# Activation-table preload at the start of the feed-forward phases on the scalar engine

A Trainium2 kernel in raw Bass, reviewed for correctness before it was run.

## The reference

~~~python
import jax, jax.numpy as jnp
from jax import lax
import numpy as np
D_MODEL = 1024
BATCH = 1
SEQ = 256
DEPTH = 2
DEC_BATCH = 8
DEC_SEQ = 4
PAST_LEN = 2048
PAGE_SIZE = 128
N_AB_LAYERS = (DEPTH + 1) // 2
N_C_LAYERS = DEPTH // 2
H_A = 8
N_A = 64
C_A = H_A * N_A
W_LORA = 64
A_LORA = 64
G_LORA = 128
A_SHIFT_COLS = 3 * C_A + W_LORA + A_LORA + G_LORA
RWKV_GN_EPS = 64e-5
H_B = 4
DK_B = 128
DV_B = 128
C_B = H_B * DV_B
RET_CHUNK = 128
ROPE_THETA = 10000.0
RET_GN_EPS = 1e-5
AB_COLS = A_SHIFT_COLS + 2 * H_B * DK_B + 2 * C_B
H_C = 8
DK_C = 128
DV_C = 128
C_C = H_C * DV_C
CONV_W = 4
GDN_CHUNK = 64
N_QKV_C = 2 * H_C * DK_C + C_C
C_COLS = N_QKV_C + 2 * H_C + C_C
D_FF = 2816
LN_EPS = 1e-5
DEEPNORM_ALPHA = (2 * DEPTH) ** 0.25
DEEPNORM_BETA = (8 * DEPTH) ** -0.25
kernel_name = 'rwkv7_retnet_gdn_macaron_deepnorm_step'
def layer_norm(x, g, b):
    xf = x.astype(jnp.float32)
    xc = xf - jnp.mean(xf, -1, keepdims=True)
    var = jnp.mean(xc * xc, -1, keepdims=True)
    return xc * lax.rsqrt(var + LN_EPS) * g + b
def group_norm(x, g, b, eps):
    xf = x.astype(jnp.float32)
    xc = xf - jnp.mean(xf, -1, keepdims=True)
    var = jnp.mean(xc * xc, -1, keepdims=True)
    shp = x.shape[-2:]
    return xc * lax.rsqrt(var + eps) * g.reshape(shp) + b.reshape(shp)
def l2_normalize(x):
    xf = x.astype(jnp.float32)
    return xf * lax.rsqrt(jnp.maximum(jnp.sum(xf * xf, -1, keepdims=True), 1e-12))
def swiglu(x, wg, wu, wd):
    return (jax.nn.silu(x @ wg) * (x @ wu)) @ wd
def rotary(x, pos):
    half = x.shape[-1] // 2
    inv_freq = 1.0 / (ROPE_THETA ** jnp.linspace(0.0, 1.0, half, dtype=jnp.float32))
    ang = pos[:, None] * inv_freq[None, :]
    cos = jnp.cos(ang)[None, :, None, :]
    sin = jnp.sin(ang)[None, :, None, :]
    x1, x2 = x[..., :half], x[..., half:]
    return jnp.concatenate([x1 * cos - x2 * sin, x2 * cos + x1 * sin], -1)
def retention_log_gamma():
    return jnp.log(1.0 - jnp.exp2(-5.0 - jnp.arange(H_B, dtype=jnp.float32)))
def rwkv7_recurrence(r, decay, k, v, kk, a, S0):
    def step(S, inp):
        r_t, w_t, k_t, v_t, kk_t, a_t = inp
        sk = jnp.einsum('bhvk,bhk->bhv', S, kk_t)
        S = (S * w_t[:, :, None, :] - sk[..., None] * (kk_t * a_t)[:, :, None, :]
             + v_t[..., None] * k_t[:, :, None, :])
        return S, jnp.einsum('bhvk,bhk->bhv', S, r_t)
    xs = tuple(jnp.moveaxis(t.astype(jnp.float32), 1, 0) for t in (r, decay, k, v, kk, a))
    S, o = lax.scan(step, S0.astype(jnp.float32), xs)
    return jnp.moveaxis(o, 0, 1), S
def retention_chunked(q, k, v, S0):
    Bn, L, H, DK = q.shape
    DV = v.shape[-1]
    C = RET_CHUNK if L % RET_CHUNK == 0 else L
    n = L // C
    blk = lambda t: t.astype(jnp.float32).reshape(Bn, n, C, H, t.shape[-1]).transpose(1, 0, 3, 2, 4)
    q, k, v = blk(q), blk(k), blk(v)
    lg = retention_log_gamma()
    idx = jnp.arange(C, dtype=jnp.float32)
    rel = idx[:, None] - idx[None, :]
    causal = rel >= 0
    dmat = jnp.where(causal, jnp.exp(jnp.where(causal, rel, 0.0)[None] * lg[:, None, None]), 0.0)
    xi = jnp.exp((idx[None, :] + 1.0) * lg[:, None])[..., None]
    zeta = jnp.exp((C - 1.0 - idx[None, :]) * lg[:, None])[..., None]
    g_chunk = jnp.exp(C * lg)[:, None, None]
    inner = (jnp.einsum('nbhid,nbhjd->nbhij', q, k) * dmat) @ v
    kz = k * zeta
    def step(S, inp):
        q_c, kz_c, v_c = inp
        o = (q_c @ S) * xi
        S = g_chunk * S + jnp.swapaxes(kz_c, -1, -2) @ v_c
        return S, o
    S, cross = lax.scan(step, S0.astype(jnp.float32), (q, kz, v))
    o = (inner + cross).transpose(1, 0, 3, 2, 4).reshape(Bn, L, H, DV)
    return o, S
def gated_delta_chunked(q, k, v, g, beta, S0):
    Bn, L, H, DK = q.shape
    DV = v.shape[-1]
    C = GDN_CHUNK if L % GDN_CHUNK == 0 else L
    n = L // C
    blk4 = lambda t: t.astype(jnp.float32).reshape(Bn, n, C, H, t.shape[-1]).transpose(1, 0, 3, 2, 4)
    blk3 = lambda t: t.astype(jnp.float32).reshape(Bn, n, C, H).transpose(1, 0, 3, 2)
    q = blk4(q) * DK ** -0.5
    k, v = blk4(k), blk4(v)
    g, beta = blk3(g), blk3(beta)
    gc = jnp.cumsum(g, -1)
    idx = jnp.arange(C)
    incl = idx[:, None] >= idx[None, :]
    strict = idx[:, None] > idx[None, :]
    diff = gc[..., :, None] - gc[..., None, :]
    dmat = jnp.where(incl, jnp.exp(jnp.where(incl, diff, 0.0)), 0.0)
    kb = k * beta[..., None]
    A = jnp.where(strict, jnp.einsum('nbhid,nbhjd->nbhij', kb, k) * dmat, 0.0)
    eye = jnp.eye(C, dtype=jnp.float32)
    T = lax.linalg.triangular_solve(A + eye, jnp.broadcast_to(eye, A.shape),
                                    left_side=True, lower=True, unit_diagonal=True)
    u = T @ (v * beta[..., None])
    w = T @ (kb * jnp.exp(gc)[..., None])
    qk = jnp.einsum('nbhid,nbhjd->nbhij', q, k) * dmat
    qg = q * jnp.exp(gc)[..., None]
    kd = k * jnp.exp(gc[..., -1:] - gc)[..., None]
    g_last = jnp.exp(gc[..., -1])[..., None, None]
    def step(S, inp):
        u_c, w_c, qk_c, qg_c, kd_c, gl_c = inp
        v_new = u_c - w_c @ S
        o = qg_c @ S + qk_c @ v_new
        S = gl_c * S + jnp.swapaxes(kd_c, -1, -2) @ v_new
        return S, o
    S, o = lax.scan(step, S0.astype(jnp.float32), (u, w, qk, qg, kd, g_last))
    return o.transpose(1, 0, 3, 2, 4).reshape(Bn, L, H, DV), S
def ab_mixer(h, pos, shift_prev, S_rwkv0, S_ret0, p, i):
    Bn, L, _ = h.shape
    z = (h @ p['ab_w_in'][i]).astype(jnp.float32)
    za, zb = z[..., :A_SHIFT_COLS], z[..., A_SHIFT_COLS:]
    za_prev = jnp.concatenate([shift_prev.astype(jnp.float32)[:, None, :], za[:, :-1]], axis=1)
    zs = za + (za_prev - za) * p['rwkv_mu'][i]
    r, k, v, wd, ad, gd = jnp.split(
        zs, (C_A, 2 * C_A, 3 * C_A, 3 * C_A + W_LORA, 3 * C_A + W_LORA + A_LORA), axis=-1)
    w_log = -jax.nn.softplus(-(p['rwkv_w0'][i] + jnp.tanh(wd) @ p['rwkv_w2'][i])) - 0.5
    decay = jnp.exp(-jnp.exp(w_log))
    a = jax.nn.sigmoid(p['rwkv_a0'][i] + ad @ p['rwkv_a2'][i])
    gate = jax.nn.sigmoid(gd) @ p['rwkv_g2'][i]
    split_a = lambda t: t.reshape(Bn, L, H_A, N_A)
    kk = l2_normalize(split_a(k * p['rwkv_k_k'][i]))
    k = k * (1.0 + (a - 1.0) * p['rwkv_k_a'][i])
    r_h, k_h, v_h, a_h = split_a(r), split_a(k), split_a(v), split_a(a)
    o_a, S_rwkv = rwkv7_recurrence(r_h, split_a(decay), k_h, v_h, kk, a_h, S_rwkv0)
    o_a = (group_norm(o_a, p['rwkv_gn_g'][i], p['rwkv_gn_b'][i], RWKV_GN_EPS)
           + jnp.sum(r_h * k_h * p['rwkv_r_k'][i], -1, keepdims=True) * v_h)
    o_a = o_a.reshape(Bn, L, C_A) * gate
    qr, kr, vr, gr = jnp.split(zb, (H_B * DK_B, 2 * H_B * DK_B, 2 * H_B * DK_B + C_B), axis=-1)
    qr = rotary(qr.reshape(Bn, L, H_B, DK_B), pos)
    kr = rotary(kr.reshape(Bn, L, H_B, DK_B), pos) * DK_B ** -0.5
    o_b, S_ret = retention_chunked(qr, kr, vr.reshape(Bn, L, H_B, DV_B), S_ret0)
    o_b = group_norm(o_b, p['ret_gn_g'][i], p['ret_gn_b'][i], RET_GN_EPS).reshape(Bn, L, C_B) * jax.nn.silu(gr)
    out = jnp.concatenate([o_a, o_b], -1) @ p['ab_w_out'][i]
    return out, za[:, -1], S_rwkv, S_ret
def gdn_mixer(h, conv_prev, S0, p, i):
    Bn, L, _ = h.shape
    z = (h @ p['gdn_w_in'][i]).astype(jnp.float32)
    qkv, b_in, a_in, zg = jnp.split(z, (N_QKV_C, N_QKV_C + H_C, N_QKV_C + 2 * H_C), axis=-1)
    xp = jnp.concatenate([conv_prev.astype(jnp.float32), qkv], axis=1)
    cw = p['gdn_conv_w'][i]
    conv = xp[:, 0:L] * cw[0]
    for j in range(1, CONV_W):
        conv = conv + xp[:, j:j + L] * cw[j]
    qkv = jax.nn.silu(conv)
    q, k, v = jnp.split(qkv, (H_C * DK_C, 2 * H_C * DK_C), axis=-1)
    q = l2_normalize(q.reshape(Bn, L, H_C, DK_C))
    k = l2_normalize(k.reshape(Bn, L, H_C, DK_C))
    v = v.reshape(Bn, L, H_C, DV_C)
    beta = jax.nn.sigmoid(b_in)
    g = -jnp.exp(p['gdn_A_log'][i]) * jax.nn.softplus(a_in + p['gdn_dt_bias'][i])
    o, S = gated_delta_chunked(q, k, v, g, beta, S0)
    o = (o * lax.rsqrt(jnp.mean(o * o, -1, keepdims=True) + 1e-6) * p['gdn_norm_g'][i]
         * jax.nn.silu(zg.reshape(Bn, L, H_C, DV_C)))
    return o.reshape(Bn, L, C_C) @ p['gdn_w_out'][i], xp[:, L:], S
def trunk(x, pos0, states, p):
    st_shift, st_rwkv, st_ret, st_conv, st_gdn = states
    pos = pos0 + jnp.arange(x.shape[1], dtype=jnp.float32)
    new_shift, new_rwkv, new_ret, new_conv, new_gdn = [], [], [], [], []
    h = x
    for l in range(DEPTH):
        i = l // 2
        f = swiglu(h, p['ffn_w_gate'][l, 0], p['ffn_w_up'][l, 0], p['ffn_w_down'][l, 0])
        h = layer_norm(DEEPNORM_ALPHA * h + 0.5 * f, p['ln_g'][l, 0], p['ln_b'][l, 0])
        if l % 2 == 0:
            m, s_sh, s_rw, s_rt = ab_mixer(h, pos, st_shift[i], st_rwkv[i], st_ret[i], p, i)
            new_shift.append(s_sh)
            new_rwkv.append(s_rw)
            new_ret.append(s_rt)
        else:
            m, s_cv, s_gd = gdn_mixer(h, st_conv[i], st_gdn[i], p, i)
            new_conv.append(s_cv)
            new_gdn.append(s_gd)
        h = layer_norm(DEEPNORM_ALPHA * h + m, p['ln_g'][l, 1], p['ln_b'][l, 1])
        f = swiglu(h, p['ffn_w_gate'][l, 1], p['ffn_w_up'][l, 1], p['ffn_w_down'][l, 1])
        h = layer_norm(DEEPNORM_ALPHA * h + 0.5 * f, p['ln_g'][l, 2], p['ln_b'][l, 2])
    return h, (jnp.stack(new_shift), jnp.stack(new_rwkv), jnp.stack(new_ret),
               jnp.stack(new_conv), jnp.stack(new_gdn))
def setup_inputs(seed: int = 0) -> dict:
    key = jax.random.key(seed)
    ks = iter(jax.random.split(key, 40))
    f32 = jnp.float32
    nrm = lambda shape, scale: jax.random.normal(next(ks), shape, f32) * scale
    uni = lambda shape, lo, hi: jax.random.uniform(next(ks), shape, f32, lo, hi)
    d = {}
    d['x_prompt'] = nrm((BATCH, SEQ, D_MODEL), 1.0)
    d['x_sample'] = nrm((DEC_BATCH, DEC_SEQ, D_MODEL), 1.0)
    d['state_rwkv_shift'] = nrm((N_AB_LAYERS, DEC_BATCH, A_SHIFT_COLS), 1.0)
    d['state_rwkv'] = nrm((N_AB_LAYERS, DEC_BATCH, H_A, N_A, N_A), 0.3)
    d['state_ret'] = nrm((N_AB_LAYERS, DEC_BATCH, H_B, DK_B, DV_B), 0.3)
    d['state_gdn_conv'] = nrm((N_C_LAYERS, DEC_BATCH, CONV_W - 1, N_QKV_C), 1.0)
    d['state_gdn'] = nrm((N_C_LAYERS, DEC_BATCH, H_C, DK_C, DV_C), 0.3)
    d['ln_g'] = 1.0 + nrm((DEPTH, 3, D_MODEL), 0.02)
    d['ln_b'] = nrm((DEPTH, 3, D_MODEL), 0.02)
    d['ffn_w_gate'] = nrm((DEPTH, 2, D_MODEL, D_FF), D_MODEL ** -0.5)
    d['ffn_w_up'] = nrm((DEPTH, 2, D_MODEL, D_FF), D_MODEL ** -0.5)
    d['ffn_w_down'] = nrm((DEPTH, 2, D_FF, D_MODEL), D_FF ** -0.5 * DEEPNORM_BETA)
    d['ab_w_in'] = nrm((N_AB_LAYERS, D_MODEL, AB_COLS), D_MODEL ** -0.5)
    d['ab_w_out'] = nrm((N_AB_LAYERS, C_A + C_B, D_MODEL), (C_A + C_B) ** -0.5 * DEEPNORM_BETA)
    d['rwkv_mu'] = uni((N_AB_LAYERS, A_SHIFT_COLS), 0.0, 1.0)
    d['rwkv_w0'] = jnp.linspace(-5.0, 1.0, C_A, dtype=f32)[None, :] + nrm((N_AB_LAYERS, C_A), 0.1)
    d['rwkv_w2'] = nrm((N_AB_LAYERS, W_LORA, C_A), W_LORA ** -0.5 * 0.3)
    d['rwkv_a0'] = nrm((N_AB_LAYERS, C_A), 0.3)
    d['rwkv_a2'] = nrm((N_AB_LAYERS, A_LORA, C_A), A_LORA ** -0.5 * 0.3)
    d['rwkv_g2'] = nrm((N_AB_LAYERS, G_LORA, C_A), G_LORA ** -0.5)
    d['rwkv_k_k'] = 0.85 + nrm((N_AB_LAYERS, C_A), 0.05)
    d['rwkv_k_a'] = 1.0 + nrm((N_AB_LAYERS, C_A), 0.05)
    d['rwkv_r_k'] = nrm((N_AB_LAYERS, H_A, N_A), 0.1)
    d['rwkv_gn_g'] = 1.0 + nrm((N_AB_LAYERS, C_A), 0.02)
    d['rwkv_gn_b'] = nrm((N_AB_LAYERS, C_A), 0.02)
    d['ret_gn_g'] = 1.0 + nrm((N_AB_LAYERS, C_B), 0.02)
    d['ret_gn_b'] = nrm((N_AB_LAYERS, C_B), 0.02)
    d['gdn_w_in'] = nrm((N_C_LAYERS, D_MODEL, C_COLS), D_MODEL ** -0.5)
    d['gdn_conv_w'] = nrm((N_C_LAYERS, CONV_W, N_QKV_C), 0.5)
    d['gdn_A_log'] = jnp.log(uni((N_C_LAYERS, H_C), 1.0, 16.0))
    dt = jnp.exp(uni((N_C_LAYERS, H_C), float(np.log(1e-3)), float(np.log(1e-1))))
    d['gdn_dt_bias'] = dt + jnp.log(-jnp.expm1(-dt))
    d['gdn_norm_g'] = 1.0 + nrm((N_C_LAYERS, DV_C), 0.02)
    d['gdn_w_out'] = nrm((N_C_LAYERS, C_C, D_MODEL), C_C ** -0.5 * DEEPNORM_BETA)
    return d
def reference(x_prompt, x_sample, state_rwkv_shift, state_rwkv, state_ret, state_gdn_conv, state_gdn,
              ln_g, ln_b, ffn_w_gate, ffn_w_up, ffn_w_down, ab_w_in, ab_w_out, rwkv_mu, rwkv_w0,
              rwkv_w2, rwkv_a0, rwkv_a2, rwkv_g2, rwkv_k_k, rwkv_k_a, rwkv_r_k, rwkv_gn_g, rwkv_gn_b,
              ret_gn_g, ret_gn_b, gdn_w_in, gdn_conv_w, gdn_A_log, gdn_dt_bias, gdn_norm_g, gdn_w_out):
    p = dict(ln_g=ln_g, ln_b=ln_b, ffn_w_gate=ffn_w_gate, ffn_w_up=ffn_w_up, ffn_w_down=ffn_w_down,
             ab_w_in=ab_w_in, ab_w_out=ab_w_out, rwkv_mu=rwkv_mu, rwkv_w0=rwkv_w0, rwkv_w2=rwkv_w2,
             rwkv_a0=rwkv_a0, rwkv_a2=rwkv_a2, rwkv_g2=rwkv_g2, rwkv_k_k=rwkv_k_k, rwkv_k_a=rwkv_k_a,
             rwkv_r_k=rwkv_r_k, rwkv_gn_g=rwkv_gn_g, rwkv_gn_b=rwkv_gn_b, ret_gn_g=ret_gn_g,
             ret_gn_b=ret_gn_b, gdn_w_in=gdn_w_in, gdn_conv_w=gdn_conv_w, gdn_A_log=gdn_A_log,
             gdn_dt_bias=gdn_dt_bias, gdn_norm_g=gdn_norm_g, gdn_w_out=gdn_w_out)
    nb = x_prompt.shape[0]
    zeros = lambda shape: jnp.zeros(shape, jnp.float32)
    empty = (zeros((N_AB_LAYERS, nb, A_SHIFT_COLS)), zeros((N_AB_LAYERS, nb, H_A, N_A, N_A)),
             zeros((N_AB_LAYERS, nb, H_B, DK_B, DV_B)), zeros((N_C_LAYERS, nb, CONV_W - 1, N_QKV_C)),
             zeros((N_C_LAYERS, nb, H_C, DK_C, DV_C)))
    y_prompt, (p_shift, p_rwkv, p_ret, p_conv, p_gdn) = trunk(x_prompt, 0, empty, p)
    past = (state_rwkv_shift, state_rwkv, state_ret, state_gdn_conv, state_gdn)
    y_sample, (s_shift, s_rwkv, s_ret, s_conv, s_gdn) = trunk(x_sample, PAST_LEN, past, p)
    return (y_prompt, y_sample, p_shift, p_rwkv, p_ret, p_conv, p_gdn, s_shift, s_rwkv, s_ret, s_conv, s_gdn)
_drawn_inputs = setup_inputs
def setup_inputs(seed=0):
    import zlib
    import numpy as np
    out = dict(_drawn_inputs(seed))
    spreads = {}
    factors = {'rwkv_w2': 3.318,
     'rwkv_gn_g': 26.388,
     'rwkv_gn_b': 21.593,
     'ret_gn_g': 22.421,
     'ret_gn_b': 23.315,
     'gdn_norm_g': 75.516,
     'rwkv_r_k': 5.6}
    for name, (base, spread) in spreads.items():
        noise = np.random.default_rng([zlib.crc32(name.encode()), seed]).standard_normal(out[name].shape)
        drawn = base * np.exp(spread * noise) if base else spread * noise
        out[name] = __import__('jax').numpy.asarray(drawn.astype(out[name].dtype))
    for name, factor in factors.items():
        out[name] = (out[name] * factor).astype(out[name].dtype)
    return out
~~~

## The kernel before

This version passed the check below.

Parts that the change does not touch are left out, as marked.

~~~python
from contextlib import ExitStack
import numpy as np
import concourse.bass as bass
from concourse import mybir
F32 = mybir.dt.float32
F32R = mybir.dt.float32r
ALU = mybir.AluOpType
ACT = mybir.ActivationFunctionType
P = 128
D = 1024
DT = D // P
SEQ, DB, DS = 256, 8, 4
NS = DB * DS
T = SEQ + NS
F = 2816
FT = F // P
ALPHA = 4.0 ** 0.25
LN_EPS = 1e-5
RWKV_EPS = 64e-5
RET_EPS = 1e-5
CH = 64
LEVELS = 6
HA, HB, HC = 8, 4, 8
ZA, ZB = 14, 16
QKV = 24
PADW = 3 + SEQ + DB * 7
CONVW = PADW - 3
EM05 = float(np.exp(-0.5))
QSCALE = float(128.0 ** -0.5)
UW1 = 8 * P
UW2 = 11 * P
RAW, SPL = 4, 2
STAGES = []
# ... lines 34 to 40 left out
SPLIT_FIRST = ("conv", "gate", "za", "zb")
WRITTEN_OUT = ("za", "zb", "abo")
ZA_ORDER = [12, 13, 4, 5, 6, 7, 0, 1, 2, 3, 8, 9, 10, 11]
ZPW = 1 + SEQ + DB * 5
def layout_constants():
# ... lines 46 to 62 left out
    allc["scan"] = np.tile(np.where(first, 0.0, 1.0)[None], (P, 1))
    allc["selb"] = (s // DS == np.arange(DB)[None, :])
    allc["eps"] = np.tile(np.array([LN_EPS, 4 * LN_EPS, RWKV_EPS, RET_EPS, 1e-6, 1.0])[None], (P, 1))
# ... lines 66 to 73 left out
    pos = np.concatenate([np.arange(SEQ), np.tile(2048 + np.arange(DS), DB)]).astype(f)
    ang = (pos[None, :] * inv[:, None]).astype(f)
    ab["cos"] = np.tile(np.cos(ang.astype(np.float64)), (2, 1))
    ab["sin"] = np.tile(np.sin(ang.astype(np.float64)), (2, 1))
# ... lines 78 to 84 left out
    ab["xi"] = np.concatenate([np.tile(np.exp((np.arange(P) + 1.0) * lg[h])[None], (P, 1)) for h in range(HB)], 1)
    ab["xi4"] = np.concatenate([np.tile(np.exp((np.arange(NS) % 4 + 1.0) * lg[h])[None], (P, 1))
# ... lines 87 to 99 left out
GAMMA = [float(1.0 - 2.0 ** (-5.0 - h)) for h in range(HB)]
PCOLS = {}
# ... lines 102 to 107 left out
NPAR = _at
JOB_BANKS = 4
# ... lines 110 to 178 left out
JOBS = plan_jobs()
# ... lines 180 to 192 left out
TABLE, UNITS, _ = stage_table()
FIRST_UNIT = {}
# ... lines 195 to 207 left out
PHASES = ["ffn0", "norm0", "ab0", "norm1", "ffn1", "norm2", "ffn2", "norm3", "gdn0", "norm4", "ffn3", "norm5"]
PHASE_STAGES = {ph: ([f"up{ph[3]}", f"down{ph[3]}"] if ph[:3] == "ffn" else []) for ph in PHASES}
PHASE_STAGES["ab0"] = ["za", "zb", "abo"]
PHASE_STAGES["gdn0"] = ["ba", "qk", "v", "zg", "gdo"]
NORM_STAGE = {0: "down0", 1: "abo", 2: "down1", 3: "down2", 4: "gdo", 5: "down3"}
X_VERSION = {0: 1, 1: 3, 2: 4, 3: 5, 4: 7}
FFN_VERSION = {0: 0, 1: 3, 2: 4, 3: 7}
MIX_NAMES = {"blk", "id64", "rot", "cos", "sin", "rdec", "rdec4", "zeta", "zeta4", "xi", "xi4", "sel8"}
M_COLS = 25728
A_Z, A_KT, A_BATCH = 0, 0, 1152
A_A, A_CUM, A_EIN, A_EE = 4736, 5888, 7040, 8192
A_LD, A_KK, A_TB, A_GATE = 9344, 10496, 11648, 12800
A_NAT, A_XK, A_GT, A_H, A_S, A_PC, A_LC, A_SH = 13952, 18560, 21632, 22656, 23680, 24704, 24752, 24880
# ... lines 221 to 223 left out
G_C, G_ZG, G_RAW, G_ACC, G_CIN = 0, 6912, 9216, 16776, 17400
G_L2, G_SQ = 19200, 22528
G_XK, G_KD, G_GT, G_H, G_S, G_BATCH = 9216, 12288, 13824, 15872, 17920, 19456
G_COUT = 18000
def delta_kernel(nc, a):
    ctx = ExitStack()
    with ctx:
        def sb(name, cols, dt=F32):
            return ctx.enter_context(nc.sbuf_tensor(name, [P] + list(cols), dt))
        _sems = {}
        def sem(name):
            if name not in _sems:
                _sems[name] = ctx.enter_context(nc.semaphore(name))
# ... lines 237 to 241 left out
        with ExitStack() as region:
            xhi = region.enter_context(nc.sbuf_tensor("xhi", [P, DT, T], F32R))
            xlo = region.enter_context(nc.sbuf_tensor("xlo", [P, DT, T], F32R))
# ... lines 245 to 251 left out
        with ExitStack() as region:
            hhi = region.enter_context(nc.sbuf_tensor("hhi", [P, FT, T], F32R))
            hlo = region.enter_context(nc.sbuf_tensor("hlo", [P, FT, T], F32R))
            sg = region.enter_context(nc.sbuf_tensor("sg", [P, 2, T], F32))
            hb = region.enter_context(nc.sbuf_tensor("hb", [P, 2, T], F32))
        M = ctx.enter_context(nc.sbuf_tensor("M", [P, M_COLS], F32))
        r3 = r[:].rearrange("p (d t) -> p d t", d=DT)
        kr = r[:].rearrange("p (t x s) -> p t x s", t=4, x=2)
        gemm = [ctx.enter_context(nc.psum_tensor(f"gemm{i}", [P, 512], F32)) for i in range(4)]
        jobb = [ctx.enter_context(nc.psum_tensor(f"job{i}", [P, 512], F32)) for i in range(JOB_BANKS)]
# ... lines 262 to 320 left out
        AT = [m(A_BATCH + 4096 * s, 4, 512) for s in range(2)]
        TM = [m(A_BATCH + 4096 * s + 2048, 4, P) for s in range(2)]
        TT = [m(A_BATCH + 4096 * s + 2560, 4, P) for s in range(2)]
        YM = [m(A_BATCH + 4096 * s + 3072, 4, P) for s in range(2)]
        AM = [m(A_BATCH + 4096 * s + 3584, 4, P) for s in range(2)]
# ... lines 326 to 345 left out
        NROW = slice(0, NS)
# ... lines 347 to 717 left out
        def ab_scalar(act, env):
# ... lines 719 to 790 left out
            def between_zb(i, j, u0, use):
                k = 4 * i + j
                if k >= 12:
                    act.wait_ge(unit_done, u0 + k + 1)
                    nc.scalar.activation(b_z[:, k, :], gemm[j][:, 0:T], ACT.Silu).then_inc(bank_free[j], 1)
                if k == 1:
                    for t in range(4):
# ... lines 798 to 852 left out
        def ab_vector(dve, env):
            link = env["link"]
            V = nc.vector
# ... lines 856 to 1156 left out
        def ab_pool(pool, env):
            link = env["link"]
            G = nc.gpsimd
# ... lines 1160 to 1266 left out
        QROW = slice(32, 64)
# ... lines 1268 to 1278 left out
        TWO_HEADS = (0, 1)
# ... lines 1280 to 1476 left out
        def gdn_scalar(act, env):
# ... lines 1478 to 1488 left out
            def conv_out(k, slot):
                act.wait_ge(sem("conv"), k * 4 + 4)
                nc.scalar.activation(g_c[:, k, 0:SEQ], g_acc[:, slot, 0:SEQ], ACT.Silu)
                nc.scalar.activation(g_c[:, k, SEQ:T].rearrange("p (b s) -> p b s", s=DS), acc_sample(slot),
                                     ACT.Silu).then_inc(sem("conv_out"), 1)
            def conv_in(k0, behind):
                def consume(i, j, u0, use):
# ... lines 1496 to 1552 left out
            for s in range(2):
# ... lines 1554 to 1603 left out
                copy(key, g_c[:, 16 + 4 * s:20 + 4 * s, SEQ:T], jb(key, P).rearrange("p (h t) -> p h t", h=4))
            nc.scalar.activation(g_zg, g_zg, ACT.Silu).then_inc(sem("gated"), 1)
            act.wait_ge(*out(("dOS", 1, 3)))
            act.wait_ge(*out(("dsT", 1)))
# ... lines 1608 to 1625 left out
        def gdn_vector(dve, env):
            link = env["link"]
            V = nc.vector
# ... lines 1629 to 1845 left out
        def gdn_pool(pool, env):
            link = env["link"]
            G = nc.gpsimd
# ... lines 1849 to 1878 left out
                            pool.wait_ge(sem("g_t0"), 2 * s + j + 1)
                        G.tensor_tensor(g_am[j], g_lt[j], mask4(f"lev{l}", P), ALU.mult).then_inc(sem("g_masked"), 1)
                pool.wait_ge(sem("q_ke"), s + 1)
                link(G.memset(q_kq, 0.0))
                for b in range(DB):
                    G.tensor_copy(q_kq[:, :, 68 * b:68 * b + 4], q_tmp[:, :, 4 * b:4 * b + 4])
                    ins = G.tensor_copy(q_kq[:, :, 68 * b + 32:68 * b + 36], g_q[:, :, SEQ + 4 * b:SEQ + 4 * b + 4])
                ins.then_inc(sem("q_kb"), 1)
                pool.wait_ge(sem("q_dexp"), s + 1)
                G.tensor_tensor(q_dx, q_dx, bc(C("up4", NROW)[:, NS:2 * NS], 1, 4), ALU.mult)
                G.tensor_tensor(q_dy, q_dy, bc(C("low0", NROW)[:, 0:NS], 1, 4), ALU.mult).then_inc(sem("q_dmask"), 1)
                pool.wait_ge(*out(("dchain", s, 3)))
                pool.dma_start(a["gdn_p"][:, 4 * s:4 * s + 4, :], g_s[:, 2, :, :]).then_inc(sem("gdn_p_stored"), 16)
                pool.wait_ge(sem("q_t0"), s + 1)
                G.tensor_tensor(q_am, q_lt, bc(C("lev1", NROW)[:, 0:NS], 1, 4), ALU.mult)
                link(G.tensor_tensor(q_tt, q_lt, bc(C("lev0", NROW)[:, 0:NS], 1, 4), ALU.mult))
                G.tensor_tensor(q_tt, bc(C("ident", NROW)[:, 0:NS], 1, 4), q_tt,
                                ALU.subtract).then_inc(sem("q_masked"), 1)
                pool.wait_ge(*full(("dsX", s)))
                for h in range(4):
                    G.tensor_tensor(g_s0[h], g_s0[h], bc(g_egc[:, h, 4:12], 2, P), ALU.mult
                                    ).then_inc(sem("s0_scaled"), 1)
                for h in range(4):
                    for q in range(2):
                        pool.wait_ge(*out(("dsS", s, h, q)))
                    pool.dma_start(a["gdn_s"][:, 4 * s + h], g_s0[h]).then_inc(sem("gdn_s_stored"), 16)
                if s == 0:
                    pool.wait_ge(sem("gdn_s_stored"), 64)
                    states_in(1)
            pool.wait_ge(sem("gdn_s_stored"), 128)
            pool.wait_ge(sem("gdn_p_stored"), 32)
            low_parts(pool, G, 6, 1, lambda d: g_c[:, 16 + d, :])
        block = ctx.enter_context(nc.Block())
        phases = PHASES
        @block.sync
        def _(sp):
            for st in [s for ph in phases for s in PHASE_STAGES[ph]]:
                kind, n, u0, _ = TABLE[st]
                src, row, w = (a["w2"], W2_ROW[st], UW2) if kind == "down" else (a["w1"], W1_ROW[st], UW1)
                def load(i, j, u0=u0, src=src, row=row, w=w):
                    sp.wait_ge(lo_ready, i * 4 + (u0 + j - RAW + 1))
                    slot = (u0 + j) % RAW
                    sp.dma_start(raw[slot][:, 0:w], src[i * 4 + (row + j)]).then_inc(raw_in[slot], 16)
                if u0 == 0:
                    for j in range(4):
                        sp.dma_start(raw[j][:, 0:w], src[row + j]).then_inc(raw_in[j], 16)
                    with sp.Fori(1, n // 4) as i:
                        for j in range(4):
                            sp.wait_ge(lo_ready, i * 4 + (j - RAW + 1))
                            sp.dma_start(raw[j][:, 0:w], src[i * 4 + (row + j)]).then_inc(raw_in[j], 16)
                else:
                    units(sp, n, load)
            n = int(phases[-1][-1])
            for q in range(2):
                sp.wait_ge(sem("x_new"), DT * n + 4 * q + 4)
                sp.dma_start(a["y"][:, 4 * q:4 * q + 4, :], x[:, 4 * q:4 * q + 4, :]).then_inc(sem("y_stored"), 16)
            sp.wait_ge(sem("y_stored"), 32)
        def width(unit):
            return UW2 if FIRST_UNIT[unit][1] == "down" else UW1
        def last_unit():
            st = [s for ph in phases for s in PHASE_STAGES[ph]][-1]
            return TABLE[st][2] + TABLE[st][1]
        def next_width(u0, kind, i, j):
            if not isinstance(i, int):
                return UW2 if kind == "down" else UW1
            u = u0 + 4 * i + j + 2
            return width(u) if u < last_unit() else 0
        def split_hi(act, i, c, w):
            act.wait_ge(raw_in[c % RAW], (i + (c // 4 + 1)) * 16)
            if c >= SPL:
                act.wait_ge(unit_done, i * 4 + (c - SPL + 1))
            nc.scalar.activation(whi[c % SPL][:, 0:w], raw[c % RAW][:, 0:w], ACT.Copy).then_inc(hi_ready, 1)
        def split_lo(dve, i, c, w):
            dve.wait_ge(hi_ready, i * 4 + (c + 1))
            nc.vector.tensor_tensor(wlo[c % SPL][:, 0:w], raw[c % RAW][:, 0:w],
                                    whi[c % SPL][:, 0:w].bitcast(F32), ALU.subtract).then_inc(lo_ready, 1)
        @block.tensor
        def _(pe):
            at = [0]
            def start(key):
                assert JOBS[key] == at[0], (key, at[0])
                at[0] += 1
                wait_count(pe, *empty(key))
                return jobb[bank_of(key)]
            def stage(name, version, behind=None):
                kind, n, u0, use = TABLE[name]
                def body(i, j):
                    pe.wait_ge(lo_ready, i * 4 + (u0 + j + 1))
                    s = (u0 + j) % SPL
                    if kind == "down":
                        bank, parts, f0 = gemm[j - j % 2], 11, 11 * (j % 2)
                        hi, lo = hhi, hlo
                    else:
                        bank, parts, f0 = gemm[j], 8, 0
                        hi, lo = xhi, xlo
                    first_unit = isinstance(i, int) and i == 0 and j == 0
                    if kind == "down" and isinstance(i, int) and i == 0 and j < 2:
                        pe.wait_ge(hid_lo, FT * version + 11 * (j + 1))
                    if kind != "down" or j % 2 == 0:
                        wait_count(pe, bank_free[j], i + use[j])
                    for q in range(parts):
                        w = slice(q * P, (q + 1) * P)
                        first = q == 0 and f0 == 0
                        last = q == parts - 1 and (kind != "down" or j % 2 == 1)
                        if first_unit and kind != "down":
                            pe.wait_ge(x_hi, DT * version + q + 1)
                        pe.matmul(bank[:, 0:T], whi[s][:, w], hi[:, f0 + q, :], start=first, stop=False)
                        pe.matmul(bank[:, 0:T], wlo[s][:, w], hi[:, f0 + q, :], start=False, stop=False)
                        if first_unit and kind != "down":
                            pe.wait_ge(x_lo[q % 2], DT // 2 * version + q // 2 + 1)
                        mm = pe.matmul(bank[:, 0:T], whi[s][:, w], lo[:, f0 + q, :], start=False, stop=last)
                    mm.then_inc(unit_done, 1)
                    if behind:
                        behind(4 * i + j)
                units(pe, n, body, peel=True, loop=kind not in WRITTEN_OUT)
            def norm(n):
                pe.wait_ge(sem("const_in"), 64)
                bank = start(("mean", n))
                pe.wait_ge(sem("summed"), n + 1)
                pe.matmul(bank[:, 0:T], C("mean"), xsum[:], start=True, stop=False)
                stage_read(pe, NORM_STAGE[n])
                pe.matmul(bank[:, 0:T], C("mean"), r3[:, DT - 1, :], start=False, stop=True
                          ).then_inc(filled[bank_of(("mean", n))], 1)
                bank = start(("var", n))
                for d in range(DT):
                    pe.wait_ge(sem("squared"), DT * n + d + 1)
                    mm = pe.matmul(bank[:, 0:T], C("mean"), x[:, d, :], start=(d == 0), stop=(d == DT - 1))
                mm.then_inc(filled[bank_of(("var", n))], 1)
            env = dict(start=start, stage=stage)
            for ph in phases:
                kind, n = ph[:-1], int(ph[-1])
                if kind == "ffn":
                    stage(f"up{n}", FFN_VERSION[n])
                    stage(f"down{n}", n)
                elif kind == "norm":
                    norm(n)
                elif kind == "ab":
                    ab_tensor(pe, env)
                elif kind == "gdn":
                    gdn_tensor(pe, env)
        @block.scalar
        def _(act):
            chain = [0]
            def link(ins):
                chain[0] += 1
                ins.then_inc(sem("act_chain"), 1)
                act.wait_ge(sem("act_chain"), chain[0])
            def stage(name, consume):
                kind, n, u0, use = TABLE[name]
                def body(i, j):
                    w = next_width(u0, kind, i, j)
                    if kind not in SPLIT_FIRST:
                        consume(i, j, u0, use)
                    if w:
                        split_hi(act, i, u0 + j + 2, w)
                    if kind in SPLIT_FIRST:
                        consume(i, j, u0, use)
                units(act, n, body, peel=u0 == 0 or kind in SPLIT_FIRST, loop=kind not in WRITTEN_OUT)
            def silu(i, j, u0, use):
                if j % 2 == 0:
                    act.wait_ge(unit_done, i * 4 + (u0 + j + 1))
                    if j == 0 or j == 2:
                        wait_count(act, bank_free[j + 1], i + use[j + 1])
                    nc.scalar.activation(sg[:, j // 2, :], gemm[j][:, 0:T], ACT.Silu).then_inc(bank_free[j], 1)
            def idle(i, j, u0, use):
                pass
            def preload(func):
                nc.scalar.activation(one_[:, 0:1], one_[:, 1:2], func)
            def norm(n):
                if n == 0:
                    act.wait_ge(sem("const_in"), 64)
                    act.wait_ge(sem("one_set"), 1)
                preload(ACT.Sqrt)
                for d in range(DT):
                    if d < DT - 1:
                        act.wait_ge(sem("centred"), (DT - 1) * n + d + 1)
                    else:
                        act.wait_ge(*out(("mean", n)))
                    nc.scalar.activation(x[:, d, :], r3[:, d, :], ACT.Square).then_inc(sem("squared"), 1)
                act.wait_ge(*full(("var", n)))
                eps = C("eps")[:, (0 if n in (1, 4) else 1):][:, 0:1]
                nc.scalar.activation(m(0, T), jobb[bank_of(("var", n))][:, 0:T], ACT.Sqrt,
                                     bias=eps).then_inc(drained[bank_of(("var", n))], 1)
                for d in range(DT):
                    act.wait_ge(sem("scaled"), DT * n + d + 1)
                    b = pc("ln_b", n * DT + d)
                    nc.scalar.activation(x[:, d, :], r3[:, d, :], ACT.Identity, bias=b).then_inc(sem("x_new"), 1)
                    if f"norm{n}" != phases[-1]:
                        nc.scalar.activation(xhi[:, d, :], r3[:, d, :], ACT.Identity, bias=b).then_inc(x_hi, 1)
            for q in range(2):
                act.dma_start(x[:, 4 * q:4 * q + 4, :], a["x"][:, 4 * q:4 * q + 4, :]).then_inc(sem(f"x_in{q}"), 16)
            for q in range(2):
                act.wait_ge(sem(f"x_in{q}"), 16)
                for d in range(4 * q, 4 * q + 4):
                    nc.scalar.activation(xhi[:, d, :], x[:, d, :], ACT.Copy).then_inc(x_hi, 1)
                split_hi(act, 0, q, UW1)
            env = dict(link=link, stage=stage, idle=idle)
            for ph in phases:
                kind, n = ph[:-1], int(ph[-1])
                if kind == "ffn":
                    stage(f"up{n}", silu)
                    stage(f"down{n}", idle)
                elif kind == "norm":
                    norm(n)
                elif kind == "ab":
                    ab_scalar(act, env)
                elif kind == "gdn":
                    gdn_scalar(act, env)
        @block.vector
        def _(dve):
            chain = [0]
            def link(ins):
                chain[0] += 1
                ins.then_inc(sem("dve_chain"), 1)
                dve.wait_ge(sem("dve_chain"), chain[0])
            def stage(name, consume):
                kind, n, u0, use = TABLE[name]
                def body(i, j):
                    w = next_width(u0, kind, i, j)
                    if kind not in SPLIT_FIRST:
                        consume(i, j, u0, use)
                    if w:
                        split_lo(dve, i, u0 + j + 2, w)
                    if kind in SPLIT_FIRST:
                        consume(i, j, u0, use)
                units(dve, n, body, peel=u0 == 0 or kind in SPLIT_FIRST, loop=kind not in WRITTEN_OUT)
            def gated(ffn):
                def consume(i, j, u0, use):
                    if j % 2 == 1:
                        h = j // 2
                        dve.wait_ge(unit_done, i * 4 + (u0 + j + 1))
                        dve.wait_ge(bank_free[j - 1], i + (use[j - 1] + 1))
                        wait_count(dve, hid_lo, i * 2 + FT * ffn)
                        nc.vector.tensor_tensor(hb[:, h, :], sg[:, h, :], gemm[j][:, 0:T],
                                                ALU.mult).then_inc(bank_free[j], 1)
                return consume
            def residual(scale, kind):
                def consume(i, j, u0, use):
                    if kind == "down":
                        if j % 2 == 0:
                            return
                        bank, d = j - 1, i * 2 + j // 2
                    else:
                        bank, d = j, i * 4 + j
                    dve.wait_ge(unit_done, i * 4 + (u0 + j + 1))
                    nc.vector.scalar_tensor_tensor(out=r3[:, d, :], in0=x[:, d, :], scalar=scale,
                                                   in1=gemm[bank][:, 0:T], op0=ALU.mult,
                                                   op1=ALU.add).then_inc(bank_free[bank], 1)
                return consume
            def norm(n, stage_name):
                if n == 0:
                    dve.wait_ge(sem("const_in"), 64)
                stage_read(dve, stage_name)
                dve.wait_ge(*full(("mean", n)))
                for d in range(DT):
                    ins = nc.vector.tensor_tensor(r3[:, d, :], r3[:, d, :], jobb[bank_of(("mean", n))][:, 0:T],
                                                  ALU.subtract)
                    if d < DT - 1:
                        ins.then_inc(sem("centred"), 1)
                    else:
                        ins.then_inc(drained[bank_of(("mean", n))], 1)
                dve.wait_ge(*out(("var", n)))
                link(nc.vector.reciprocal(m(T, T), m(0, T)))
                for d in range(DT):
                    nc.vector.scalar_tensor_tensor(out=r3[:, d, :], in0=r3[:, d, :], scalar=pc("ln_g", n * DT + d),
                                                   in1=m(T, T), op0=ALU.mult, op1=ALU.mult
                                                   ).then_inc(sem("scaled"), 1)
                if f"norm{n}" != phases[-1]:
                    low_parts(dve, nc.vector, X_VERSION[n], 0, lambda d: x[:, d, :])
            for q in range(2):
                dve.wait_ge(sem(f"x_in{q}"), 16)
                for d in (4 * q, 4 * q + 2):
                    dve.wait_ge(x_hi, d + 1)
                    nc.vector.tensor_tensor(xlo[:, d, :], x[:, d, :], xhi[:, d, :].bitcast(F32), ALU.subtract
                                            ).then_inc(x_lo[0], 1)
                split_lo(dve, 0, q, UW1)
            env = dict(link=link, stage=stage, residual=residual)
            for ph in phases:
                kind, n = ph[:-1], int(ph[-1])
                if kind == "ffn":
                    stage(f"up{n}", gated(n))
                    stage(f"down{n}", residual(2.0 * ALPHA, "down"))
                elif kind == "norm":
                    norm(n, NORM_STAGE[n])
                elif kind == "ab":
                    ab_vector(dve, env)
                elif kind == "gdn":
                    gdn_vector(dve, env)
        @block.gpsimd
        def _(pool):
            nc.gpsimd.memset(one_[:], 1.0).then_inc(sem("one_set"), 1)
            pool.dma_start(cst[:], a["const"]).then_inc(sem("const_in"), 16)
            pool.dma_start(mixc[:, 0:CONST_AB.shape[1]], a["const_ab"]).then_inc(sem("const_in"), 16)
            pool.dma_start(par[:], a["par"]).then_inc(sem("const_in"), 16)
            pool.dma_start(g2w2, a["lora"]).then_inc(sem("const_in"), 16)
            chain = [0]
            def link(ins):
                chain[0] += 1
                ins.then_inc(sem("pool_chain"), 1)
                pool.wait_ge(sem("pool_chain"), chain[0])
            def split_x(version):
                low_parts(pool, nc.gpsimd, version, 1, lambda d: x[:, d, :])
            def sum_tiles(n):
                kind, _, _, use = TABLE[NORM_STAGE[n]]
                for d in range(DT - 1):
                    bank = 2 * (d % 2) if kind == "down" else d % 4
                    pool.wait_ge(bank_free[bank], use[bank] + (d // 2 if kind == "down" else d // 4) + 1)
                    if d == 0:
                        continue
                    ins = nc.gpsimd.tensor_tensor(xsum[:], r3[:, 0, :] if d == 1 else xsum[:], r3[:, d, :], ALU.add)
                    if d < DT - 2:
                        link(ins)
                ins.then_inc(sem("summed"), 1)
            def split_hidden(ffn):
                use = TABLE[f"up{ffn}"][3]
                def tile(i, h):
                    f = i * 2 + h
                    pool.wait_ge(bank_free[2 * h + 1], i + (use[2 * h + 1] + 1))
                    nc.gpsimd.tensor_copy(hhi[:, f, :], hb[:, h, :]).then_inc(hid_hi, 1)
                    pool.wait_ge(hid_hi, f + (FT * ffn + 1))
                    nc.gpsimd.tensor_tensor(hlo[:, f, :], hb[:, h, :], hhi[:, f, :].bitcast(F32),
                                            ALU.subtract).then_inc(hid_lo, 1)
                with pool.Fori(0, FT // 2) as i:
                    tile(i, 0)
                    tile(i, 1)
            env = dict(link=link, version=split_x)
            split_x(0)
            for ph in phases:
                kind, n = ph[:-1], int(ph[-1])
                if kind == "ffn":
                    split_hidden(n)
                elif kind == "norm":
                    sum_tiles(n)
                    if n == 1:
                        pool.wait_ge(sem("stored"), 80)
                    if ph != phases[-1]:
                        split_x(X_VERSION[n])
                    if n == 1 and "gdn0" in phases:
                        pool.dma_start(mixc[:, 0:CONST_GD.shape[1]], a["const_gd"]).then_inc(sem("const_gd_in"), 16)
                elif kind == "ab":
                    ab_pool(pool, env)
                elif kind == "gdn":
                    gdn_pool(pool, env)
            pool.wait_ge(sem("stored"), 80)
            if "gdn0" in phases:
                pool.wait_ge(sem("conv_stored"), 16)
                pool.wait_ge(sem("gdn_p_stored"), 32)
                pool.wait_ge(sem("gdn_s_stored"), 128)
def _tiles(v):
    return v.reshape(-1, P).T
def _w1(w):
    k, n = w.shape
    return w.reshape(k // P, P, n // P, P).transpose(2, 1, 0, 3).reshape(n // P, P, (k // P) * P)
def lay_out(i):
    f = np.float32
    x = np.concatenate([i["x_prompt"].reshape(SEQ, D), i["x_sample"].reshape(NS, D)], 0)
    a = {"x": x.reshape(T, DT, P).transpose(2, 1, 0)}
    w1, w2 = [], []
    for name, kind, n in STAGES:
        if kind == "up":
            f_ = int(name[2:])
            g, u = (_w1(i[k][f_ // 2, f_ % 2]) for k in ("ffn_w_gate", "ffn_w_up"))
            w1.append(np.stack([g, u], 1).reshape(n, P, UW1))
        elif kind == "down":
            f_ = int(name[4:])
            w = _w1(i["ffn_w_down"][f_ // 2, f_ % 2])
            w2.append(w.reshape(DT, P, 2, UW2).transpose(0, 2, 1, 3).reshape(n, P, UW2))
        elif name == "za":
            w1.append(_w1(i["ab_w_in"][0][:, :ZA * P])[ZA_ORDER])
        elif name == "zb":
            w1.append(_w1(i["ab_w_in"][0][:, ZA * P:]))
        elif name == "abo":
            w1.append(_w1(i["ab_w_out"][0]))
        elif name == "qk":
            w1.append(_w1(i["gdn_w_in"][0][:, :16 * P]))
        elif name == "v":
            w1.append(_w1(i["gdn_w_in"][0][:, 16 * P:QKV * P]))
        elif name == "ba":
            w = np.zeros((D, P), f)
            w[:, 0:HC] = i["gdn_w_in"][0][:, QKV * P:QKV * P + HC]
            w[:, 32:32 + HC] = i["gdn_w_in"][0][:, QKV * P + HC:QKV * P + 2 * HC]
            w1.append(_w1(w))
        elif name == "zg":
            w1.append(_w1(i["gdn_w_in"][0][:, QKV * P + 2 * HC:]))
        elif name == "gdo":
            w1.append(_w1(i["gdn_w_out"][0]))
    a["w1"], a["w2"] = np.concatenate(w1, 0), np.concatenate(w2, 0)
    par = np.zeros((P, NPAR), f)
    def put(name, v, rows=slice(0, P)):
        at, w = PCOLS[name]
        par[rows, at:at + w] = v
    put("ln_g", _tiles(i["ln_g"].reshape(-1)))
    put("ln_b", _tiles(i["ln_b"].reshape(-1)))
    for name, key in (("mu", "rwkv_mu"), ("w0", "rwkv_w0"), ("a0", "rwkv_a0"), ("kk", "rwkv_k_k"), ("ka", "rwkv_k_a"),
                      ("rk", "rwkv_r_k"), ("gng", "rwkv_gn_g"), ("gnb", "rwkv_gn_b"), ("rgg", "ret_gn_g"),
                      ("rgb", "ret_gn_b")):
        put(name, _tiles(i[key][0].reshape(-1)))
    put("conv", _tiles(i["gdn_conv_w"][0].reshape(-1)))
    put("ng", i["gdn_norm_g"][0].reshape(P, 1))
    put("alog", i["gdn_A_log"][0].reshape(HC, 1), slice(32, 32 + HC))
    put("dtb", i["gdn_dt_bias"][0].reshape(HC, 1), slice(32, 32 + HC))
# ... lines 2280 to 2288 left out
OUTS = {"y": (P, DT, T), "shift_out": (P, ZA, 9), "rwkv_p": (P, 4, 64), "rwkv_s": (P, 4, DB, 64),
# ... lines 2290 to 2302 left out
def declare(nc, arrays):
    aps = {k: nc.dram_tensor(f"in_{k}_dram", v.shape, mybir.dt.from_np(v.dtype), kind="ExternalInput").ap()
           for k, v in arrays.items()}
    for k, shape in OUTS.items():
        aps[k] = nc.dram_tensor(f"out_{k}_dram", shape, F32, kind="ExternalOutput").ap()
# ... lines 2308 to 2317 left out
~~~

## The change

The change moves the load of the Silu activation table out of the critical path of each feed-forward phase. A one-column dummy ACTIVATE with `ACT.Silu` is issued before the `up` stage, as the norm phases already do with `ACT.Sqrt`. The table switch then overlaps the wait for the first matmul units, and the first real `silu` consumer starts without it.

~~~diff
--- before.py
+++ after.py
@@ -2075,8 +2075,9 @@
             env = dict(link=link, stage=stage, idle=idle)
             for ph in phases:
                 kind, n = ph[:-1], int(ph[-1])
                 if kind == "ffn":
+                    preload(ACT.Silu)
                     stage(f"up{n}", silu)
                     stage(f"down{n}", idle)
                 elif kind == "norm":
                     norm(n)
~~~

## The check

The check is the build for the chip, then a run in the instruction-level simulator with its race detector on. The run must end, and the outputs must be finite and agree with the reference within bounds. The ways it can end:

A. it passes
B. a data race: two accesses to the same memory (SBUF, PSUM or DRAM) that nothing orders, a PSUM bank conflict among them
C. a semaphore race: a wait that different increments can meet, or an increment or clear that is not ordered with a wait and can change what the wait sees
D. deadlock or hang: instructions wait on each other for ever, whether the build finds the cycle, the simulator stops, or the run times out
E. NaN or inf turns up in an output or on the way
F. wrong values: finite, but they differ from the reference by more than the check allows
G. a read of memory that was never written or still holds another tile's data, or an access out of bounds
H. the build refuses the kernel: no space, an operand or instruction that the hardware rules do not allow, or a check of the builder such as low-precision accumulation
I. the chip stops the program with an error

## The review, before the run

The change adds one instruction per feed-forward phase, four in all. `preload(ACT.Silu)` expands to `nc.scalar.activation(one_[:, 0:1], one_[:, 1:2], func)`. It carries no wait and no increment. What matters is who else touches `one_` and what orders them.

**Who writes `one_`.** The only fill shown is on Pool: `nc.gpsimd.memset(one_[:], 1.0).then_inc(sem("one_set"), 1)`. It covers both columns and signals `one_set`.

**Who waits for `one_set`.** The only wait shown is in the scalar `norm`, under `if n == 0:`, as `act.wait_ge(sem("one_set"), 1)`. Before the change, the first use of `one_` on ScalarE was the Sqrt preload just after that wait. `PHASES` begins with `"ffn0", "norm0"`, so the new preload for ffn0 comes ahead of the wait.

**Is there another path from Pool to ScalarE before the ffn0 preload?** ScalarE's instructions up to that point are these:
- Two `act.dma_start` loads of `x`, issued by ScalarE itself, and waits on `x_in0` and `x_in1` at 16.
- Eight Copy activations into `xhi`, each incrementing `x_hi`. That orders ScalarE before Pool, the wrong direction.
- `split_hi(act, 0, q, UW1)` for q = 0, 1. It waits on `raw_in[0]` and `raw_in[1]` at 16. SP raises those from its first four loads, which wait for nothing. The guard `if c >= SPL` is false for c = 0 and 1, so `unit_done` is not waited on.

None of these semaphores depends on Pool. The first indirect path is Pool's `split_x(0)` to `x_lo[1]`, to the tensor engine, to `unit_done`. ScalarE meets it only in the first `silu` or in a later `split_hi`, both inside `stage("up0", ...)` and so after the preload.

The Pool memset therefore has two unordered conflicts with ScalarE: its write of column 1 against the read, and its write of column 0 against the write. This is the place that deserves the least trust.

**How it would show.** The memset is Pool's first instruction and covers only a few columns. The preload follows two input DMAs, about 2 µs of fixed DMA cost by the Trainium skill's DMA page. In simulated time the memset almost surely lands first, so the preload reads 1.0 and not NaN. A never-written read is thus unlikely to come first. A detector that works from ordering rather than arrival time reports the pair. The overview page of the Trainium skill says the engines run in parallel and are ordered only by semaphores, so being early on another queue is no ordering.

**Later preloads.** For ffn1, ffn2 and ffn3, ScalarE has already passed the `one_set` wait in norm0. These are ordered after the memset.

**Values.** Column 0 becomes silu(1.0), about 0.731, where the Sqrt preload left 1.0. No visible feed-forward code reads it. Each norm preload rewrites it from column 1, which preload never changes, so it is 1.0 again before ab0 and gdn0. `preload` is not in `env`, so the mixers do not call it.

**Semaphore counts.** The preload increments nothing, so `unit_done`, `bank_free`, `x_hi`, `hi_ready` and the chain counts are unchanged.

**Deadlock.** No wait is added and no instruction is moved across one. Safe.

**Buffers and PSUM.** `sg`, `gemm`, `raw`, `whi` and the job banks are not touched by the new instruction. Safe.

**Build rules.** Operand shapes match the existing Sqrt preload, and `ACT.Silu` is already used by `silu`, `conv_out` and `between_zb`. Python resolves `preload` because it is defined before the phase loop. Safe.

**Numerics.** Preloading a table changes no result; the compiler places table loads anyway. Safe.

Closing the gap needs `act.wait_ge(sem("one_set"), 1)` before the first Silu preload. It would cost almost nothing, since the memset is done long before.

Chances: A 8%, B 84%, C 1%, D 1%, E 1%, F 1%, G 3%, H 1%, I 0%.

Forecast: B

## The result

The version failed with a data race.

~~~text
RaceCondition: Single-core race (core 0)
READ(one) without proper synchronization with prior op WRITE(one) which is Pool instruction #5, but this READ is only synchronized with Pool instructions through #4.
Prior Instruction I-12641 :  PL Memset out=[dt.float32@one_set:[[2, 128], [1, 2]]] mode=Const constant=1065353216  update:S[one_set]++1
Current Instruction I-8528 : ACT Activation out=[dt.float32@one_set:[[2, 128], [1, 1]]] in=[dt.float32@one_set+1:[[2, 128], [1, 1]], 0, 1, 0] func=ActivationFunctionType.Silu 
~~~

## The repair

A later version passed the same check. Against the failing version:

~~~diff
--- before.py
+++ after.py
@@ -2041,19 +2041,18 @@
                         wait_count(act, bank_free[j + 1], i + use[j + 1])
                     nc.scalar.activation(sg[:, j // 2, :], gemm[j][:, 0:T], ACT.Silu).then_inc(bank_free[j], 1)
             def idle(i, j, u0, use):
                 pass
             def preload(func):
                 nc.scalar.activation(one_[:, 0:1], one_[:, 1:2], func)
             def norm(n):
                 if n == 0:
                     act.wait_ge(sem("const_in"), 64)
-                    act.wait_ge(sem("one_set"), 1)
                 preload(ACT.Sqrt)
                 for d in range(DT):
                     if d < DT - 1:
                         act.wait_ge(sem("centred"), (DT - 1) * n + d + 1)
                     else:
                         act.wait_ge(*out(("mean", n)))
                     nc.scalar.activation(x[:, d, :], r3[:, d, :], ACT.Square).then_inc(sem("squared"), 1)
                 act.wait_ge(*full(("var", n)))
                 eps = C("eps")[:, (0 if n in (1, 4) else 1):][:, 0:1]
@@ -2066,18 +2065,19 @@
                     if f"norm{n}" != phases[-1]:
                         nc.scalar.activation(xhi[:, d, :], r3[:, d, :], ACT.Identity, bias=b).then_inc(x_hi, 1)
             for q in range(2):
                 act.dma_start(x[:, 4 * q:4 * q + 4, :], a["x"][:, 4 * q:4 * q + 4, :]).then_inc(sem(f"x_in{q}"), 16)
             for q in range(2):
                 act.wait_ge(sem(f"x_in{q}"), 16)
                 for d in range(4 * q, 4 * q + 4):
                     nc.scalar.activation(xhi[:, d, :], x[:, d, :], ACT.Copy).then_inc(x_hi, 1)
                 split_hi(act, 0, q, UW1)
+            act.wait_ge(sem("one_set"), 1)
             env = dict(link=link, stage=stage, idle=idle)
             for ph in phases:
                 kind, n = ph[:-1], int(ph[-1])
                 if kind == "ffn":
                     preload(ACT.Silu)
                     stage(f"up{n}", silu)
                     stage(f"down{n}", idle)
                 elif kind == "norm":
                     norm(n)
~~~

## Which parts matter

Each of these was run through the same check:

- only the part of the repair at lines 2050 to 2050 (from `act.wait_ge(sem("one_set"), 1)`) of the failing version: failed with a data race, as before
- only the part of the repair at lines 2075 to 2075 (from `env = dict(link=link, stage=stage, idle=idle)`) of the failing version: passed the check

## Why

**The fault.** The added line `preload(ACT.Silu)` runs `nc.scalar.activation(one_[:, 0:1], one_[:, 1:2], func)`. It reads column 1 of `one_` and writes column 0. The only fill of `one_` shown is on Pool: `nc.gpsimd.memset(one_[:], 1.0).then_inc(sem("one_set"), 1)`.

ScalarE's only wait shown on that semaphore stood in `norm`, under `if n == 0:`. `PHASES` starts with `"ffn0", "norm0"`, so the preload of ffn0 comes before that wait in ScalarE's program.

Before the ffn0 preload ScalarE waits for `x_in0` and `x_in1`, which its own DMAs raise. It also waits for `raw_in[0]` and `raw_in[1]`, which SP's first loads raise. In `split_hi(act, 0, q, UW1)` c is 0 or 1, so `if c >= SPL` is false and `unit_done` is not waited for. None of these waits leads back to the Pool memset.

The message says the same. The prior instruction is the Pool Memset that updates `S[one_set]`. The current one is an ACT Activation with `func=ActivationFunctionType.Silu` on the two columns. The read is ordered after Pool instructions "through #4", while the memset is "Pool instruction #5".

The Silu preloads of ffn1, ffn2 and ffn3 follow norm0's wait in ScalarE's own order. By elimination, the reported read belongs to ffn0.

**The repair.** The added `act.wait_ge(sem("one_set"), 1)` stands after the input loop and before the phase loop. Every preload therefore follows the memset's own increment. That orders the read of column 1 and also the write of column 0, which the memset covers too. This cures the fault: it supplies the missing order between the two engines.

The deleted wait in `norm` has nothing to do with the cure. Once the earlier wait exists, the later one is redundant, because the same engine has already seen `one_set` at 1.

The runs of parts decide this. The new wait alone, with the old one kept, passed. The deletion alone failed with a data race, as before.

**Not settled.** The message reports the read. It does not say whether the overlapping write of column 0 would have been reported as well. It does not show what orders Pool instructions up to #4 with ScalarE. It does not say whether the memset had in fact landed when the preload ran. No timing is shown, so the gain from the preload is not established.

## On a chip

The ordering gap is real on a chip: the overview page of the Trainium skill says engines run in parallel and that unsynchronised access to the same memory is a hazard. By the code shown, harm to the outputs is unlikely, since nothing visible uses the result of the ffn0 preload, and norm0 waits for the memset and rewrites column 0 from column 1 before the mixers run. Lines left out could hold another reader of `one_`, and no chip run is shown.

## The review in hindsight

The review was right. The deciding step was to put the phase order beside the place of the wait: "`PHASES` begins with `"ffn0", "norm0"`, so the new preload for ffn0 comes ahead of the wait." It then went through every earlier ScalarE wait and found none that depends on Pool.

It also kept arrival time apart from ordering, which is why it chose the race over a read of unwritten memory. The wait it proposed, before the first Silu preload, is the part of the repair that passed alone.

One small slip: it called the memset "Pool's first instruction". It is the first line of the shown Pool block, but the tool counts it as Pool instruction #5. The ordering argument did not depend on that; the estimate that the memset lands first rested on it in part.

## What to carry to other kernels

When a helper gets a new call site, list the memory it touches and find the wait that protected its former first use. If that wait stands at the old call site, an earlier call runs without it. A dummy instruction whose result is thrown away still reads and writes memory, so it needs the same ordering as any other. Likely arrival time on another engine does not replace a semaphore wait.
